# A change to a kernel

A Trainium2 kernel in Tile. Each change is traced through the code before it is run; then its result is given, and at the end why.

## The inputs

From the reference program:

~~~python
D_MODEL = 1024
BATCH = 1
SEQ = 1024
DEPTH = 1
CHUNK = 64
D_MIX = D_MODEL
N_GROUPS = 4
GW = D_MIX // N_GROUPS
HEAD_DIM = 64
N_HEADS_GROUP = GW // HEAD_DIM
ATTN_LEFT_CHUNKS = 8
N_BAND = ATTN_LEFT_CHUNKS + 1
REL_CLIP = 256
ATTN_SCALE = HEAD_DIM ** -0.5
NEG_INF = -1e30
RWKV_W_RANK = 32
RWKV_A_RANK = 32
RWKV_G_RANK = 64
RWKV_GN_EPS = HEAD_DIM * 1e-5
LRU_CONV = 4
LRU_C = 8.0
LRU_BLOCKS = N_HEADS_GROUP
LRU_BLOCK_DIM = GW // LRU_BLOCKS
ATTN_COLS = 3 * GW
HGRN_COLS = 4 * GW
RWKV_COLS = 3 * GW + RWKV_W_RANK + RWKV_A_RANK + RWKV_G_RANK
LRU_COLS = 2 * GW
D_IN = ATTN_COLS + HGRN_COLS + RWKV_COLS + LRU_COLS
MLP_HIDDEN = 4 * D_MODEL
RMS_EPS = 1e-6
kernel_name = 'hybrid_chunk_causal_block'
~~~

The reference program's inputs, by name, type and shape:

~~~text
x: float32 [1, 1024, 1024]
norm_mix_pre: float32 [1, 1024]
norm_mix_post: float32 [1, 1024]
norm_mlp_pre: float32 [1, 1024]
norm_mlp_post: float32 [1, 1024]
w_in: float32 [1, 1024, 3200]
w_out: float32 [1, 1024, 1024]
attn_rel_bias: float32 [1, 4, 513]
hgrn_lb_logits: float32 [1, 256]
hgrn_norm: float32 [1, 256]
rwkv_mu: float32 [1, 896]
rwkv_w0: float32 [1, 256]
rwkv_w2: float32 [1, 32, 256]
rwkv_a0: float32 [1, 256]
rwkv_a2: float32 [1, 32, 256]
rwkv_g2: float32 [1, 64, 256]
rwkv_k_k: float32 [1, 256]
rwkv_k_a: float32 [1, 256]
rwkv_r_k: float32 [1, 4, 64]
rwkv_ln_w: float32 [1, 256]
rwkv_ln_b: float32 [1, 256]
lru_conv_w: float32 [1, 4, 256]
lru_conv_b: float32 [1, 256]
lru_wa: float32 [1, 4, 64, 64]
lru_ba: float32 [1, 256]
lru_wx: float32 [1, 4, 64, 64]
lru_bx: float32 [1, 256]
lru_lambda: float32 [1, 256]
mlp_w1: float32 [1, 1024, 4096]
mlp_w2: float32 [1, 4096, 1024]
~~~

## The kernel

This version passes the check below. Parts that the changes do not touch are left out, as marked.

~~~python
import math
from contextlib import ExitStack
import concourse.bass as bass
import concourse.tile as tile
from concourse import mybir
from concourse._compat import with_exitstack
F32 = mybir.dt.float32
F32R = mybir.dt.float32r
BF16 = mybir.dt.bfloat16
I32 = mybir.dt.int32
AF = mybir.ActivationFunctionType
ALU = mybir.AluOpType
AX = mybir.AxisListType
MULT, ADD, SUB, MAX, MIN = ALU.mult, ALU.add, ALU.subtract, ALU.max, ALU.min
PSUM = bass.MemoryType.PSUM
DRAM = bass.MemoryType.DRAM
P = 128
D = 1024
SEQ = 1024
TH = 512
NK = 8
NHID = 32
NA, NB, NC, ND = 16, 11, 6, 3
NHI, NLO = 8, 9
PB = {"fm": 2, "pa": 2, "py": 1, "ph": 1}
CH = 64
RMS_EPS = 1e-6
GN_EPS = 64 * 1e-5
GELU_C = math.sqrt(2.0 / math.pi)
DECAY_C = math.exp(-0.5)
PRIO_UP = 200
NFILL = 4
NWR, NHL, NHO, NS1, NHL2, NHL3, NHO2, NR2, NXR, NJ = 4, 6, 2, 6, 12, 2, 6, 8, 4, 2
KORD = ((0, 1, 2, 3, 4, 5, 6, 7), (4, 5, 6, 7, 2, 3, 0, 1))
PO0 = (("fm", "fm", "pa", "pa"), ("fm", "fm", "pa", "pa"))
PO1 = (("fm", "fm", "pa", "pa"), ("py", "fm", "pa", "ph"))
NQ = NHID // 4
NTAIL = 2
ORDER = ("RALH", "RHAL")
PRIO = {"p1": 130, "R1": 200, "Rs00": 535, "Ah30": 730, "Rs11": 30, "Hq0": 400, "Ah11": 400, "At1": 400,
# ... lines 41 to 44 left out
LEVELS = (32, 16, 8, 4, 2, 1)
VEC = {}
# ... lines 47 to 51 left out
NVEC = _n
W_LO, W_K, W_R, W_V = 2560, 2048, 1792, 2304
H_Q, H_F, H_I, H_G = 768, 1024, 1280, 1536
A_Q, A_K, A_V = 0, 256, 512
L_X, L_G = 2688, 2944
def win_groups():
    fm = [W_LO, W_K, W_K + P, W_R, W_R + P, W_V, W_V + P, H_F, H_F + P, H_Q, H_Q + P]
    out = [(c, P) for c in fm]
    out += [(H_I, 256), (H_G, 256)]
    out += [(c, P) for c in (A_K, A_K + P, A_Q, A_Q + P)]
    out += [(A_V, 256)]
    out += [(c, P) for c in (L_X, L_X + P, L_G, L_G + P)]
    return out
@with_exitstack
def body(ctx: ExitStack, tc: tile.TileContext, A: dict, out: bass.AP, dbg=None, stop_after=None):
    nc = tc.nc
    V, S, G, T = nc.vector, nc.scalar, nc.gpsimd, nc.tensor
    const = ctx.enter_context(tc.tile_pool(name="const", bufs=1))
    dram = ctx.enter_context(tc.tile_pool(name="dram", bufs=1, space=DRAM))
    small = ctx.enter_context(tc.tile_pool(name="small", bufs=2))
    uid = [0]
    sec = ExitStack()
    def at(*key):
        sec.close()
        n = PRIO.get("".join(map(str, key)), 0)
        if n:
            sec.enter_context(tc.high_priority(offset=n))
    def nm(base):
        uid[0] += 1
        return f"{base}_{uid[0]}"
    def bank(name, tag="pa"):
        return psp.tile([P, 512], F32, tag=tag, name=nm(name), bufs=PB[tag])
    def bank2(name):
        return psp.tile([P, 2, 512], F32, tag="pb", name=nm(name), bufs=1)
    def load(name, shape, pool=const):
        t = pool.tile(shape, F32, tag=name, name=name)
        nc.sync.dma_start(t[:], A[name])
        return t
    vecs = const.tile([P, NVEC], F32, tag="vecs", name="vecs")
    ident = const.tile([P, P], F32, tag="ident", name="ident")
    ones = const.tile([P, P], F32, tag="ones", name="ones")
    G.memset(ones[:], 1.0)
    bcol = const.tile([P, 4], F32, tag="bcol", name="bcol")
# ... lines 95 to 98 left out
    warm = const.tile([P, 1], F32, tag="warm", name="warm")
    S.activation(warm[:], bcol[:, 0:1], AF.Sqrt)
    B_EPS, B_LN, B_4EPS, B_GN = (bcol[:, i:i + 1] for i in range(4))
    def vec(name, i=0):
        c = VEC[name] + i
        return vecs[:, c:c + 1]
    consts = {}
    def load_consts():
# ... lines 107 to 112 left out
        lm8 = keep.tile([P, 6 * CH], mybir.dt.uint8, tag="lm8", name="lm8")
        V.tensor_copy(lm8[:], lm)
        consts["lmask"] = lm8
        om = keep.tile([P, 25], F32, tag="om", name="om")
# ... lines 117 to 122 left out
    def wraw(src):
        raw = wpool[0].tile([P, 1024], F32, tag="wr", name=nm("wr"), bufs=2)
        nc.sync.dma_start(raw[:], src)
        return raw
    def wload(src, eng=None):
        return wparts(wraw(src), eng)
    def wparts(raw, eng=None):
        wp = wpool[0]
        hi = wp.tile([P, 1024], F32R, tag="wh", name=nm("wh"))
        S.copy(hi[:], raw[:])
        lo = wp.tile([P, 1024], F32R, tag="wl", name=nm("wl"))
        (eng or G).tensor_tensor(lo[:], raw[:], hi[:].bitcast(F32), SUB)
        return hi, lo
    def split(eng_lo, hi, lo, src, scale=None):
        S.copy(hi, src)
        eng_lo.tensor_tensor(lo, src, hi.bitcast(F32), SUB)
    part1 = ctx.enter_context(ExitStack())
    wpool = [part1.enter_context(tc.tile_pool(name="wp", bufs=2))]
    psp_ = ctx.enter_context(ExitStack())
    psp = psp_.enter_context(tc.tile_pool(name="psp", bufs=1, space=PSUM))
    hp = part1.enter_context(tc.tile_pool(name="hp", bufs=8))
    ma = part1.enter_context(tc.tile_pool(name="ma", bufs=2))
    right = ctx.enter_context(ExitStack())
    keep = right.enter_context(tc.tile_pool(name="keep", bufs=1, side="right"))
    mx = right.enter_context(tc.tile_pool(name="mx", bufs=2, side="right"))
    def u(name, dt=F32):
        return ma.tile([P, 512], dt, tag="ua", name=nm(name), bufs=NA)
    def u3(name, w, dt=F32):
        return ma.tile([P, 512 // w, w], dt, tag="ua", name=nm(name), bufs=NA)
    def ub(name, dt=F32):
        return mx.tile([P, 512], dt, tag="ub", name=nm(name), bufs=NB)
    def uc(name, dt=F32):
        return mx.tile([P, 512], dt, tag="uc", name=nm(name), bufs=NC)
    def ud(name, dt=F32):
        return mx.tile([P, 512], dt, tag="ud", name=nm(name), bufs=ND)
    def ub3(name, w, dt=F32):
        return mx.tile([P, 512 // w, w], dt, tag="ub", name=nm(name), bufs=NB)
    def w4(name, shape):
        return mx.tile(shape, F32, tag="w4", name=nm(name), bufs=2)
    early = {}
    lastc = keep.tile([P, 7], F32, name="lastc")
    x3c = [keep.tile([P, 3], F32, name=f"x3c{j}") for j in range(2)]
    hlast = [keep.tile([P, 1], F32, name=f"hlast{j}") for j in range(2)]
    kk = [keep.tile([P, SEQ], F32, name=f"kk{j}") for j in range(2)]
    vv = keep.tile([P, NK, 256], F32, name="vv")
    sp8 = keep.tile([P, 4], F32, name="sp8")
    zqs = [keep.tile([P, 4, 2, CH], F32, name=f"zq{i}") for i in range(2)]
    rs_ = [keep.tile([P, 4], F32, name=f"rs{i}") for i in range(2)]
    rb_ = [keep.tile([P, TH], F32, name=f"rb{i}") for i in range(2)]
    Sbds = [keep.tile([P, 2, P], F32, name=f"Sbd{i}") for i in range(2)]
    hS = [keep.tile([P, CH], F32, name=f"hS{j}") for j in range(2)]
# ... lines 174 to 178 left out
    x1d = dram.tile([SEQ, D], F32, name="x1d")
    mixd = [dram.tile([NK, P, TH], F32, name=f"mixd{i}") for i in range(2)]
    def parts_in(hf, k, h):
        hi = hp.tile([P, TH], F32R, tag="hh", name=nm("hh"), bufs=NHI)
        S.mul(hi[:], h[:], vec("g_pre", k))
        lo = hp.tile([P, TH], F32R, tag="hl", name=nm("hl"), bufs=NLO)
        V.scalar_tensor_tensor(lo[:], h[:], vec("g_pre", k), hi[:].bitcast(F32), MULT, SUB)
        return hi, lo
    def xload(hf, k, tile):
        h = tile([P, TH], F32, name=nm("xT"))
        nc.sync.dma_start(h[:], A["xT"][:, k, hf * TH:(hf + 1) * TH])
        return h
    def inv_rms(pss, rs):
        S.activation(rs[:], pss, AF.Sqrt, bias=B_EPS, scale=1.0 / D)
        V.reciprocal(rs[:], rs[:])
    def spread(hf):
        rb = bank("rb")
        for t in range(4):
            dg = small.tile([P, P], F32, tag="pdg", name=nm("pdg"))
            V.tensor_scalar(dg[:], ident[:], rs_[hf][:, t:t + 1], None, MULT)
            T.matmul(rb[:, t * P:(t + 1) * P], ones[:], dg[:], start=True, stop=True)
        S.copy(rb_[hf][:], rb[:])
    def prep0():
# ... lines 202 to 204 left out
        for k in range(NK):
            xs.append(xload(0, k, lambda s, d, name: hp.tile(s, d, tag="hl", name=name, bufs=NLO)))
            if k < 2:
                ws.append(wraw(wsrc[cols[k]][0]))
        nc.sync.dma_start(ident[:], A["ident"])
        for k, h in enumerate(xs):
            hs.append(parts_in(0, k, h))
            if k < 2:
# ... lines 213 to 217 left out
    def stats(hf):
        ss = small.tile([P, 4, 2], F32, tag="prs", name=nm("prs"))
        for t in range(4):
            for n in range(2):
                xt = ub("xsq")
                nc.sync.dma_start(xt[:], A["x"][hf * TH + t * P:hf * TH + (t + 1) * P, n * 512:(n + 1) * 512])
                S.activation(xt[:], xt[:], AF.Square, accum_out=ss[:, t, n:n + 1])
        V.tensor_tensor(rs_[hf][:], ss[:, :, 0], ss[:, :, 1], ADD)
        inv_rms(rs_[hf][:], rs_[hf])
    def prep1():
        hs = []
        for k in range(NK):
            h = xload(1, k, lambda s, d, name: hp.tile(s, d, tag="hl", name=name, bufs=NLO))
            hs.append(parts_in(1, k, h))
        return hs
    done = {}
    def proj_pair(hs, *cols):
        w = [early.pop(c) if c in early else wload(wsrc[c][0]) for c in cols]
        pss = [bank("fm", "fm") for _ in cols]
        for k in range(NK):
            for ps, (wh, wl) in zip(pss, w):
                mm_in(ps, wh, wl, hs, k)
        done.update(zip(cols, pss))
    def mm_in(ps, wh, wl, hs, k):
        hi, lo = hs[k]
        ks = slice(k * P, (k + 1) * P)
        T.matmul(ps[:], wh[:, ks], hi[:], start=(k == 0), stop=False, skip_group_check=True)
        T.matmul(ps[:], wl[:, ks], hi[:], start=False, stop=False, skip_group_check=True)
        T.matmul(ps[:], wh[:, ks], lo[:], start=False, stop=(k == NK - 1), skip_group_check=True)
    def proj_fm(hs, col):
        if col in done:
            return done.pop(col)
        wh, wl = wload(wsrc[col][0])
        ps = bank("fm", "fm")
        for k in range(NK):
            mm_in(ps, wh, wl, hs, k)
        return ps
    def proj_tm(hs, col):
        pss = [bank("tm", "fm") for _ in range(2)]
        for i, src in enumerate(wsrc[col]):
            wh, wl = wload(src)
            for t in range(4):
# ... lines 260 to 270 left out
    def c3(ap, t=CH):
        return ap.rearrange("p (c t) -> p c t", t=t)
    rw_state = {}
    def rwkv_shift(hf, ps, j, name):
# ... lines 275 to 281 left out
        if hf == 0:
            V.tensor_copy(xs[:, 0:1], tmp[:, 0:1])
            V.tensor_copy(lastc[:, j:j + 1], pc[:, TH - 1:TH])
        else:
            V.scalar_tensor_tensor(xs[:, 0:1], lastc[:, j:j + 1], vec("mu", j), tmp[:, 0:1], MULT, ADD)
        return xs
    def rwkv(hf, hs):
# ... lines 289 to 297 left out
        al, be, kt, rt, vt = [], [], [], [], []
        pbon = bank("pbon")
        lam = small.tile([P, 2, 8], F32, tag="lam", name=nm("lam"))
        for j in range(2):
            at("Rs", j, hf)
            pw = bank("pw")
            T.matmul(pw[:], lo2[0:32, j * P:(j + 1) * P], lot[0:32, :], start=True, stop=True)
            sg = u("sg")
            S.activation(sg[:], pw[:], AF.Tanh, scale=0.5, bias=om[:, 21 + j:22 + j])
            V.tensor_scalar(sg[:], sg[:], 0.5, 0.5, MULT, ADD)
            pa = bank("pa")
            T.matmul(pa[:], lo2[32:64, j * P:(j + 1) * P], lot[32:64, :], start=True, stop=True)
            a = u("aa")
# ... lines 311 to 313 left out
            E = u("E")
# ... lines 315 to 328 left out
            S.activation(sq[:], k[:], AF.Square, scale=vec("k_k", j))
            pss = bank("pss")
            for t in range(4):
                T.matmul(pss[:, 2 * t:2 * t + 2], sq[:, t * P:(t + 1) * P], consts["bones"][:],
                         start=True, stop=True)
            n2 = small.tile([P, 8], F32, tag="n2", name=nm("n2"))
            V.tensor_scalar(n2[:], pss[:, 0:8], 1e-24, None, MAX)
            V.reciprocal(n2[:], n2[:])
            pnb = bank("pnb")
            nb = u("nb")
            S.copy(nb[:].rearrange("p (n d) -> p n d", d=CH), n2[:].unsqueeze(2).to_broadcast([P, 8, CH]))
            for t in range(4):
                T.transpose(pnb[:, t * P:(t + 1) * P], nb[:, t * P:(t + 1) * P], ident[:])
# ... lines 342 to 345 left out
            V.scalar_tensor_tensor(a3[:, :, 1:CH], k3[:, :, 1:CH], om[:, 9 + j:10 + j], e3[:, :, 0:CH - 1], MULT, MULT)
            V.tensor_scalar(a3[:, :, 0:1], k3[:, :, 0:1], om[:, 9 + j:10 + j], None, MULT)
            S.copy(lam[:, j, :], e3[:, :, CH - 1])
            r = rwkv_shift(hf, proj_fm(hs, W_R + j * P), j, "xr")
            rk = k2
            G.tensor_tensor(rk[:], r[:], k2[:], MULT)
            rt_ = r
            V.tensor_tensor(rt_[:], r[:], E[:], MULT)
            for t in range(4):
                T.matmul(pbon[:, 4 * t + 2 * j:4 * t + 2 * j + 2], rk[:, t * P:(t + 1) * P],
                         consts["rkw"][:, 2 * j:2 * j + 2], start=True, stop=True)
            v = rwkv_shift(hf, proj_fm(hs, W_V + j * P), 4 + j, "xv")
            pv = bank("pv")
            for t in range(4):
                T.transpose(pv[:, t * P:(t + 1) * P], v[:, t * P:(t + 1) * P], ident[:])
            vj = u3("vt", P)
            S.copy(vj[:], pv[:].rearrange("p (t f) -> p t f", f=P))
            vt.append(vj)
            al.append(al_)
            be.append(be_)
            kt.append(kt_)
            rt.append(rt_)
        bon = small.tile([P, 16], F32, tag="bon", name=nm("bon"))
        S.copy(bon[:], pbon[:, 0:16])
        QUADS = ((0, 0), (1, 1), (0, 1), (1, 0))
        def half(i):
            return slice(64 * i, 64 * i + 64)
        at("Rc", hf)
        Ld, Lo = u3("Ld", 32), u3("Lo", 32)
        plt = bank2("plt")
        for ti in range(4):
            for j in range(2):
                o = half(2 * ti + j)
                for p, cc in QUADS:
                    csl = half(2 * ti + cc)
                    T.matmul(plt[half(cc), p, o], be[j][half(p), csl], al[j][half(p), csl], start=True, stop=True)
        p4 = plt[:].rearrange("q p (n t) -> q p n t", t=CH)
        for b in range(4):
            r = slice(32 * b, 32 * b + 32)
            cc = 32 * (b % 2)
            S.copy(Ld[r].rearrange("q (p n) t -> q p n t", p=2), p4[r, :, :, cc:cc + 32])
        for c in range(2):
            r = slice(64 * c, 64 * c + 32)
            S.copy(Lo[r].rearrange("q (p n) t -> q p n t", p=2), p4[r, :, :, 32:64])
        at("Ri", hf)
        d1 = dram.tile([64, 32, 32], F32, tag="d1", name=nm("d1"), bufs=2)
        d2 = dram.tile([2, 64, 32, 32], F32, tag="d2", name=nm("d2"), bufs=2)
        d1v = d1[:].rearrange("(n b) s t -> b s n t", b=4)
        for b in range(4):
            nc.sync.dma_start(d1v[b], Ld[32 * b:32 * b + 32, :, :])
        Lb = w4("Lb", [P, 32, 32])
        for q in range(2):
            nc.sync.dma_start(Lb[64 * q:64 * q + 64], d1[:])
        X = u3("X", 16)
        G.memset(X[:], 0.0)
        for q in range(2):
            xq = X[64 * q:64 * q + 64, 16 * q:16 * q + 16, :].rearrange("p r c -> p (r c)")
            G.memset(xq[:, 0:256:17], 1.0)
        tmpx = u("tmpx")
        for jj in range(31):
            nr, ncl = 31 - jj, min(jj + 1, 16)
            tv = tmpx[:, 0:nr * ncl].rearrange("p (r c) -> p r c", c=ncl)
            V.tensor_tensor(tv, Lb[:, jj, jj + 1:32].unsqueeze(2).to_broadcast([P, nr, ncl]),
                            X[:, jj, 0:ncl].unsqueeze(1).to_broadcast([P, nr, ncl]), MULT)
            V.tensor_tensor(X[:, jj + 1:32, 0:ncl], X[:, jj + 1:32, 0:ncl], tv, ADD)
        XTt = u3("XTt", 32)
        V.tensor_copy(XTt[:], X[:].rearrange("p r c -> p c r"))
        for q in range(2):
            pq = slice(64 * q, 64 * q + 64)
            nc.sync.dma_start(d2[0, :, :, 16 * q:16 * q + 16], X[pq])
            nc.sync.dma_start(d2[1, :, 16 * q:16 * q + 16, :], XTt[pq])
        XT = w4("XT", [P, 16, CH])
        X11 = u3("X11", 32)
        d2v = d2[:].rearrange("k (n b) s t -> k b s n t", b=4)
        for b in range(4):
            r = slice(32 * b, 32 * b + 32)
            cc = 32 * (b % 2)
            nc.sync.dma_start(XT[r, :, cc:cc + 32], d2v[1, b])
            if b % 2 == 0:
                nc.sync.dma_start(X11[r, :, :], d2v[0, b])
            else:
                G.memset(XT[r, :, 0:32], 0.0)
        p1 = bank("p1")
        p13 = p1[:].rearrange("p (n c) -> p n c", c=32)
        for n in range(16):
            for c in range(2):
                T.matmul(p13[64 * c + 32:64 * c + 64, n, :], Lo[64 * c:64 * c + 32, n, :],
                         X11[64 * c:64 * c + 32, n, :], start=True, stop=True)
        T1 = u3("T1", 32)
        for c in range(2):
            r = slice(64 * c + 32, 64 * c + 64)
            S.copy(T1[r], p13[r])
        p2 = bank("p2")
        p23 = p2[:].rearrange("p (n c) -> p n c", c=32)
        for n in range(16):
            for c in range(2):
                r = slice(64 * c + 32, 64 * c + 64)
                T.matmul(p23[64 * c:64 * c + 32, n, :], T1[r, n, :], XT[r, n, 32:64], start=True, stop=True)
        for c in range(2):
            r = slice(64 * c, 64 * c + 32)
            S.copy(XT[r, :, 32:64], p23[r])
        ysb = [u3("ysb", 256) for _ in range(2)]
        st = small.tile([P, 16, 6], F32, tag="st", name=nm("st"), bufs=1)
        mv = small.tile([P, 16, 2], F32, tag="mv", name=nm("mv"), bufs=1)
        for uu in range(2):
            for i in range(2):
                ti = 2 * uu + i
                at("Rk", ti, hf)
                tsl = slice(ti * P, (ti + 1) * P)
                coup = [u("coup") for _ in range(2)]
                pcp = bank2("pcp")
                for n, (lh, rh) in enumerate(((kt, al), (be, rt), (kt, rt))):
                    for j in range(2):
                        o = half(2 * n + j)
                        for p, cc in QUADS:
                            csl = half(2 * ti + cc)
                            T.matmul(pcp[half(cc), p, o], lh[j][half(p), csl], rh[j][half(p), csl], start=True, stop=True)
                for p in range(2):
                    v4 = lambda t: t.rearrange("q (n j t) -> q n j t", j=2, t=CH)
                    V.tensor_tensor(v4(coup[p][:, 0:6 * CH]), v4(pcp[:, p, 0:6 * CH]),
                                    consts["masks"][:].rearrange("q (n t) -> q n t", t=CH).unsqueeze(2)
                                    .to_broadcast([P, 3, 2, CH]), MULT)
                L2, Ab, Ak = ([[coup[p][:, half(2 * n + j)] for j in range(2)] for p in range(2)] for n in range(3))
                pbk = bank("pbk")
                for j in range(2):
                    T.transpose(pbk[:, j * P:(j + 1) * P], be[j][:, ti * P:(ti + 1) * P], ident[:])
                    T.transpose(pbk[:, (2 + j) * P:(3 + j) * P], kt[j][:, ti * P:(ti + 1) * P], ident[:])
                bk = u3("bk", P)
                S.copy(bk[:], pbk[:].rearrange("p (n f) -> p n f", f=P))
                py = bank("py", "py")
                Rs = mx.tile([P, 256], F32, tag="Rs", name=nm("Rs"), bufs=2)
                Us = mx.tile([P, 256], F32, tag="Us", name=nm("Us"), bufs=2)
                pc = bank("pc")
                pr, pu = pc[:, 0:256], pc[:, 256:512]
                for o, M in ((pr, L2), (py, Ak)):
                    for h in range(4):
                        j, p = h // 2, h % 2
                        for cc in range(2):
                            T.matmul(o[half(cc), half(h)], M[p][j][half(cc)], vt[j][half(cc), ti, half(p)],
                                     start=(h == 0), stop=False, skip_group_check=True)
                for cc in range(2):
                    c = 2 * ti + cc
                    r = slice(64 * cc, 64 * cc + 64)
                    csl = slice(c * CH, (c + 1) * CH)
                    Sbd = rw_state.get("S")
                    if Sbd is not None:
# ... lines 492 to 496 left out
                        SL = mx.tile([P, 2, P], F32, tag="SL", name=nm("SL"), bufs=1)
# ... lines 498 to 500 left out
                    for h in range(4):
                        j, p = h // 2, h % 2
                        n = 8 * p + 2 * ti + j
                        T.matmul(pu[r, 64 * h:64 * h + 64], XT[r, n, :], Rs[r, 64 * h:64 * h + 64],
                                 start=False, stop=True, skip_group_check=True)
                    S.copy(Us[r, :], pu[r, :])
                    psS = bank("psS")
                    for h in range(4):
                        j, p = h // 2, h % 2
# ... lines 510 to 517 left out
                    for p in range(2):
                        q = slice(64 * p, 64 * p + 64)
                        for j in range(2):
                            if Sbd is None:
                                V.tensor_scalar(Sn[q, j, q], psS[q, j * CH:(j + 1) * CH], lam[q, j, c:c + 1], None, MULT)
                            else:
                                V.scalar_tensor_tensor(Sn[q, j, q], psS[q, j * CH:(j + 1) * CH], lam[q, j, c:c + 1],
                                                       SL[q, j, q], MULT, ADD)
                    rw_state["S"] = Sn
                for h in range(4):
                    j, p = h // 2, h % 2
                    for cc in range(2):
                        T.matmul(py[half(cc), half(h)], Ab[p][j][half(cc)], Us[half(cc), half(h)],
                                 start=False, stop=True, skip_group_check=True)
                S.copy(ysb[uu][:, i, :], py[:, 0:256])
# ... lines 533 to 536 left out
        rstd = small.tile([P, 16], F32, tag="grs", name=nm("grs"), bufs=1)
        S.activation(rstd[:], mv[:, :, 1], AF.Sqrt, bias=B_GN)
        V.reciprocal(rstd[:], rstd[:])
        for uu in range(2):
            ns = slice(8 * uu, 8 * uu + 8)
            y = ysb[uu]
            y3 = y[:].rearrange("p t (h d) -> p (t h) d", d=CH)
            bv = u3("bv", 256)
            for j in range(2):
                G.tensor_tensor(bv[:, :, j * P:(j + 1) * P].rearrange("p t (h d) -> p t h d", d=CH),
                                vt[j][:, 2 * uu:2 * uu + 2, :].rearrange("p t (h d) -> p t h d", d=CH),
                                bon[:, ns].rearrange("p (t h) -> p t h", h=4)[:, :, 2 * j:2 * j + 2].unsqueeze(3)
                                .to_broadcast([P, 2, 2, CH]), MULT)
            G.tensor_tensor(bv[:], bv[:], consts["lnb"][:].unsqueeze(1).to_broadcast([P, 2, 256]), ADD)
            V.tensor_tensor(y3, y3, mv[:, ns, 0:1].to_broadcast([P, 8, CH]), SUB)
            V.tensor_tensor(y3, y3, rstd[:, ns].unsqueeze(2).to_broadcast([P, 8, CH]), MULT)
            V.tensor_tensor(y[:], y[:], consts["lnw"][:].unsqueeze(1).to_broadcast([P, 2, 256]), MULT)
            V.tensor_tensor(y[:], y[:], bv[:], ADD)
            pg = bank("pg")
            for i in range(2):
                t = 2 * uu + i
# ... lines 558 to 563 left out
    def to_mix(y, hf, f0, tile2k, ptag):
        for j in range(2):
            pm = bank("pm", ptag)
            for t in range(4):
                T.transpose(pm[:, t * P:(t + 1) * P], y[t // 2][:, t % 2, j * P:(j + 1) * P], ident[:])
            m = tile2k("mx")
            S.copy(m[:], pm[:])
            nc.sync.dma_start(mixd[hf][f0 + j], m[:])
    def hgrn(hf, hs):
# ... lines 573 to 575 left out
        kp = mx.tile([P, 2, 512], F32, tag="kp", name=nm("kp"), bufs=1)
# ... lines 577 to 594 left out
        for j in range(2):
            pq = proj_fm(hs, H_Q + j * P)
            q = ub("q")
            V.tensor_tensor(q[:], pq[:], rb_[hf][:], MULT)
            q2 = ub("q2")
            S.activation(q2[:], q[:], AF.Tanh, scale=0.5)
# ... lines 601 to 618 left out
        for j in range(2):
            key, cum, q2 = fq[j]
            at("Hz", j, hf)
            G.tensor_tensor(gg[j][:], gg[j][:],
                            consts["hnorm"][:, j * P:(j + 1) * P].unsqueeze(1).to_broadcast([P, 4, P]), MULT)
            att = [ub3("att", P) for _ in range(2)]
            for p in range(2):
                G.memset(att[p][:], 0.0)
            for li, h in enumerate(LEVELS):
                v4 = lambda t: t.rearrange("p (b two h) -> p b two h", two=2, h=h)
                z = ub("z")
                z4 = v4(z[:])
                if h > 1:
                    c4 = v4(cum[:])
                    ref = c4[:, :, 0, h - 1:h].to_broadcast([P, TH // (2 * h), h])
                    G.tensor_tensor(z4[:, :, 1, :], c4[:, :, 1, :], ref, SUB)
                    G.tensor_tensor(z4[:, :, 0, :], ref, c4[:, :, 0, :], SUB)
                    S.activation(z[:], z[:], AF.Exp)
                    V.tensor_tensor(z4[:, :, 0, :], z4[:, :, 0, :], v4(key)[:, :, 0, :], MULT)
                else:
                    G.tensor_tensor(z4[:, :, 1, :], v4(cum[:])[:, :, 1, :], v4(cum[:])[:, :, 0, :], SUB)
                    S.activation(z4[:, :, 1, :], z4[:, :, 1, :], AF.Exp)
                    G.tensor_copy(z4[:, :, 0, :], v4(key)[:, :, 0, :])
                zq = zqs[li % 2]
                for p in range(2):
                    r = slice(64 * p, 64 * p + 64)
                    up = lambda t: t[r].rearrange("p (t b two h) -> p t b two h", t=4, two=2, h=h)[:, :, :, 1, :]
                    V.tensor_tensor(zq[r, :, p, :].rearrange("p t (b h) -> p t b h", h=h), up(z), up(q2), MULT)
                pz = bank("pz", "ph")
                for t in range(4):
                    T.matmul(pz[:, t * P:(t + 1) * P], z[:, t * P:(t + 1) * P], zq[:, t, :, :].rearrange("p a b -> p (a b)"), start=True, stop=True)
                for p in range(2):
                    V.copy_predicated(att[p][:].rearrange("p t (b two h) -> p t b two h", two=2, h=h)[:, :, :, 1, :],
                                      lmask[:, li * CH:(li + 1) * CH].rearrange("p (b h) -> p b h", h=h).unsqueeze(1)
                                      .to_broadcast([P, 4, CH // h, h]),
                                      pz[:].rearrange("p (t c b h) -> p t c b h", t=4, c=2, h=h)[:, :, p])
            dq = ub("dq")
            G.tensor_tensor(dq[:], q2[:], key, MULT)
            pdt = bank("pdt", "ph")
            for t in range(4):
                T.matmul(pdt[:, 2 * t:2 * t + 2], dq[:, t * P:(t + 1) * P], consts["bones"][:], start=True, stop=True)
            dots = small.tile([P, 4, 2], F32, tag="dots", name=nm("dots"))
# ... lines 661 to 664 left out
            lamz = small.tile([P, 8], F32, tag="lamz", name=nm("lamz"))
# ... lines 666 to 668 left out
            ke = ub("ke")
            G.tensor_tensor(c3(ke[:]), c38[:, :, CH - 1:CH].to_broadcast([P, 8, CH]), c38, SUB)
            S.activation(ke[:], ke[:], AF.Exp)
            V.tensor_tensor(ke[:], ke[:], key, MULT)
            pke = bank("pke", "ph")
            for t in range(4):
                T.transpose(pke[:, t * P:(t + 1) * P], ke[:, t * P:(t + 1) * P], ident[:])
            ket = ub3("ket", P)
            S.copy(ket[:], pke[:].rearrange("p (t f) -> p t f", f=P))
            sall = ub3("sall", CH)
            for cc in range(2):
                pin = bank("pin", "ph")
                r = slice(64 * cc, 64 * cc + 64)
                for t in range(4):
                    for p in range(2):
                        ps_ = slice(64 * p, 64 * p + 64)
                        T.matmul(pin[ps_, t * CH:(t + 1) * CH], ket[r, t, ps_], iv[j][r, t, ps_], start=True, stop=True)
                S.copy(sall[:, cc::2, :], pin[:, 0:256].rearrange("p (t v) -> p t v", v=CH))
            for c in range(8):
                if c or hf:
                    prev = hS[j][:] if c == 0 else sall[:, c - 1, :]
                    V.scalar_tensor_tensor(sall[:, c, :], prev, lamz[:, c:c + 1], sall[:, c, :], MULT, ADD)
            o = ub3("o", P)
            for p in range(2):
                po = bank("po", "ph")
                r = slice(64 * p, 64 * p + 64)
                for t in range(4):
                    T.matmul(po[:, t * CH:(t + 1) * CH], att[p][:, t, :], iv[j][:, t, r], start=(t == 0), stop=False,
                             skip_group_check=True)
                for c in range(8):
                    st_ = hS[j][r, :] if c == 0 else sall[r, c - 1, :]
                    if c == 0 and hf == 0:
                        continue
                    t, cc = c // 2, c % 2
                    T.matmul(po[64 * cc:64 * cc + 64, t * CH:(t + 1) * CH], qe[r, c * CH:(c + 1) * CH], st_,
                             start=False, stop=True, skip_group_check=True)
                G.tensor_tensor(o[:, :, r], iv[j][:, :, r], dots[:, :, p:p + 1].to_broadcast([P, 4, CH]), MULT)
                V.tensor_tensor(o[:, :, r], po[:, 0:256].rearrange("p (t v) -> p t v", v=CH), o[:, :, r], ADD)
            G.tensor_copy(hS[j][:], sall[:, 7, :])
            sq = ub("osq")
            S.activation(sq[:].rearrange("p (t f) -> p t f", f=P), o[:], AF.Square)
            ms = small.tile([P, 8], F32, tag="hms", name=nm("hms"))
# ... lines 711 to 713 left out
            o3 = o[:].rearrange("p t (h v) -> p (t h) v", v=CH)
            V.tensor_tensor(o3, o3, ms[:].unsqueeze(2).to_broadcast([P, 8, CH]), MULT)
            V.tensor_tensor(o[:], o[:], gg[j][:], MULT)
            if dbg:
                dbg(f"yb{hf}{j}", o)
            pm = bank("pm", "ph")
            for t in range(4):
                T.transpose(pm[:, t * P:(t + 1) * P], o[:, t, :], ident[:])
# ... lines 722 to 724 left out
    def attention(hf, hs):
# ... lines 726 to 728 left out
        for j in range(2):
            pk = proj_fm(hs, A_K + j * P)
            V.tensor_tensor(kk[j][:, t0:t0 + TH], pk[:], rb_[hf][:], MULT)
            pq = proj_fm(hs, A_Q + j * P)
            q = ud("q")
            V.scalar_tensor_tensor(q[:], pq[:], 0.125, rb_[hf][:], MULT, MULT)
            qs.append(q)
        pv = proj_tm(hs, A_V)
        for t in range(4):
            S.mul(vv[:, 4 * hf + t, :], pv[t], rs_[hf][:, t:t + 1])
        for j in range(2):
            bias = mx.tile([P, 2, 640], F32, tag="bias", name=nm("bias"), bufs=1)
            for t in range(4):
# ... lines 742 to 745 left out
                b = 4 * hf + t
                nk = min(640, P * (b + 1))
                k0 = P * (b + 1) - nk
                w = 320 if nk == 640 else nk
                qsl = slice(t * P, (t + 1) * P)
                scs = [mx.tile([P, 640], F32, tag="sc", name=nm("sc"), bufs=2) for _ in range(2)]
                stat2 = small.tile([P, 2, 4], F32, tag="stat", name=nm("stat"), bufs=2)
                for pi in range(nk // w):
# ... lines 754 to 758 left out
                    for p in range(2):
                        stat = stat2[:, p, :]
                        V.tensor_tensor_reduce(
                            scs[p][:, pi * w:(pi + 1) * w], ps[:, p, 0:w],
                            bias[:, p, 640 - nk + pi * w:640 - nk + (pi + 1) * w],
                            scale=-1.0, scalar=3.0e38 if pi == 0 else stat[:, 0:1], op0=ADD, op1=MIN,
                            accum_out=stat[:, pi:pi + 1])
                nkb = nk // P
                g = (nkb + 1) // 2
                pts = []
                for p in range(2):
# ... lines 770 to 772 left out
                    pt = mx.tile([P, 5, P], F32, tag="pt", name=nm("pt"), bufs=2)
# ... lines 774 to 781 left out
                rn = mx.tile([P, P], F32, tag="rn", name=nm("rn"), bufs=3)
                S.copy(rn[:].rearrange("p (n d) -> p n d", d=CH), stat2[:, :, 3:4].to_broadcast([P, 2, CH]))
                pav = bank2("pav")
                T.transpose(pav[:, 1, 0:P], rn[:], ident[:])
                for kb in range(nkb):
                    for p in (1, 0):
                        r = slice(64 * p, 64 * p + 64)
                        hsl = slice(64 * (2 * j + p), 64 * (2 * j + p) + 64)
                        with tc.issue_after(m) if p == 0 else ExitStack():
                            m = T.matmul(pav[r, 0, 0:P], vv[:, k0 // P + kb, hsl], pts[p][:, kb, :], start=(kb == 0),
                                         stop=(kb == nkb - 1), skip_group_check=True).ins
# ... lines 793 to 795 left out
    def lru_setup():
        lam = consts["lam"][:]
        w = [keep.tile([P, 2], F32, name=f"lw{i}") for i in range(4)]
# ... lines 799 to 813 left out
    def lru(hf, hs):
# ... lines 815 to 817 left out
        cvp = mx.tile([P, 2, TH], F32, tag="cvp", name=nm("cvp"), bufs=1)
        for j in range(2):
# ... lines 820 to 831 left out
            for i in range(2):
                pg = bank("plg", "ph")
                T.matmul(pg[:], consts["lgate"][:, (2 * i + j) * P:(2 * i + j + 1) * P], cv, start=True, stop=True)
                g = uc("lg")
                if i == 0:
# ... lines 837 to 841 left out
                    V.scalar_tensor_tensor(g[:], g[:], 1.0, e[:], ADD, MULT)
                else:
                    S.activation(g[:], pg[:], AF.Tanh, scale=0.5, bias=om[:, 13 + j:14 + j])
                pgs.append(g)
# ... lines 846 to 855 left out
        for j in range(2):
            a, gi, sq = st[j]
            V.tensor_tensor(gi[:], gi[:], sq, MULT)
            V.tensor_tensor_scan(sq, a[:], gi[:], 0.0 if hf == 0 else hlast[j][:], MULT, ADD)
            if hf == 0:
                G.tensor_copy(hlast[j][:], sq[:, TH - 1:TH])
# ... lines 862 to 876 left out
    def out_load(hf, land=None):
        mhl = {}
        for k in KORD[hf]:
            m = land[k] if land else hp.tile([P, TH], F32, tag="hl", name=nm("mraw"), bufs=NLO)
            nc.sync.dma_start(m[:], mixd[hf][k])
            hi = hp.tile([P, TH], F32R, tag="hh", name=nm("mh"), bufs=NHI)
            lo = hp.tile([P, TH], F32R, tag="hl", name=nm("ml"), bufs=NLO)
            split(V, hi[:], lo[:], m[:])
            mhl[k] = (hi, lo)
        return mhl
    def out_mm(hf, mhl):
# ... lines 888 to 891 left out
        ss = small.tile([P, 4, 2], F32, tag="oss", name=nm("oss"))
        ys = {}
        for n in range(2):
            pss = [bank("po", tag) for tag in (PO1 if n else PO0)[hf]]
            for k2 in KORD[hf][::2]:
                k2 //= 2
                wh, wl = wload(A["wout"][n, k2], V if hf else G)
                for t in range(4):
                    for c in range(2):
# ... lines 901 to 913 left out
    def residual(hf, ys, ss):
        rs = small.tile([P, 4], F32, tag="ors", name=nm("ors"))
        V.tensor_tensor(rs[:], ss[:, :, 0], ss[:, :, 1], ADD)
        inv_rms(rs[:], rs)
        s2 = small.tile([P, 4, 2], F32, tag="oss", name=nm("oss"))
# ... lines 919 to 924 left out
        for t in range(4):
            r = slice(hf * TH + t * P, hf * TH + (t + 1) * P)
            for n in (1, 0):
# ... lines 928 to 930 left out
                V.scalar_tensor_tensor(y[:], y[:], rs[:, t:t + 1], gm[n][:], MULT, MULT)
                (V if n else G).tensor_tensor(y[:], y[:], xt[:], ADD)
                nc.sync.dma_start(x1d[r, ns], y[:])
                S.activation(xt[:], y[:], AF.Square, accum_out=s2[:, t, n:n + 1])
        r2 = small.tile([P, 4], F32, tag="mrs", name=nm("mrs"))
        V.tensor_tensor(r2[:], s2[:, :, 0], s2[:, :, 1], ADD)
        inv_rms(r2[:], r2)
        for t in range(4):
            for n in range(2):
                y = ys[t, n]
                if n:
                    V.tensor_scalar(y[:], y[:], r2[:, t:t + 1], None, MULT)
                else:
                    S.mul(y[:], y[:], r2[:, t:t + 1])
    def part2():
        right.close()
        pw1 = ctx.enter_context(tc.tile_pool(name="pw1", bufs=1, side="right", reuse_waits="tile"))
        ctx2 = ctx.enter_context(ExitStack())
        pb0 = ctx2.enter_context(tc.tile_pool(name="pb0", bufs=1, side="right", reuse_waits="tile"))
        raw0_ = ctx2.enter_context(ExitStack())
        praw0 = raw0_.enter_context(tc.tile_pool(name="praw0", bufs=1, side="right", reuse_waits="tile"))
        raw0 = [praw0.tile([P, TH], F32, name=f"raw0{k}") for k in range(NK)]
        B1 = [(pb0.tile([P, TH], F32R, name=f"b1h{k}"), pb0.tile([P, TH], F32R, name=f"b1l{k}")) for k in range(NK)]
        def raw(name):
            return pw1.tile([P, 1024], F32, tag="wr", name=nm(name), bufs=NWR)
        nhl = [0]
        hl2 = []
        def hl(name):
            nhl[0] += 1
            if hl2 and nhl[0] % (NHL + hl2[-1][1]) >= NHL:
                t = hl2[-1][0].tile([P, 2, 512], F32R, tag="hl2", name=nm(name), bufs=hl2[-1][1])
            else:
                t = pw1.tile([P, 2, 512], F32R, tag="hl", name=nm(name), bufs=NHL)
            return t
        def parts(src, name, eng):
            t = hl(name)
            S.copy(t[:, 0, :], src)
            eng.tensor_tensor(t[:, 1, :], src, t[:, 0, :].bitcast(F32), SUB)
            return t[:, 0, :], t[:, 1, :]
        hx = [[dram.tile([P, 2, 512], F32, name=f"hx{i}_{q}") for q in range(NQ)] for i in range(7)]
        tx = [[dram.tile([P, 2, 512], F32, name=f"tx{i}_{q}") for q in range(NQ)] for i in range(3)]
        def mm1(ps, w, b, start, stop):
            wh, wl = w
            for k in range(4):
                ks = slice(k * P, (k + 1) * P)
                bh, bl = b[k]
                T.matmul(ps[:], wh[:, ks], bh[:], start=(start and k == 0), stop=False, skip_group_check=True)
                T.matmul(ps[:], wh[:, ks], bl[:], start=False, stop=False, skip_group_check=True)
                T.matmul(ps[:], wl[:, ks], bh[:], start=False, stop=(stop and k == 3), skip_group_check=True)
        def relu2(dst, src):
            S.activation(dst, src, AF.Relu)
            S.activation(dst, dst, AF.Square)
        def ho(name):
            return pw1.tile([P, 512], F32, tag="ho", name=nm(name), bufs=NHO)
        def ho2(name):
            return psc.tile([P, 512], F32, tag="ho2", name=nm(name), bufs=NHO2)
        def put(p, i, h):
            nc.sync.dma_start(hx[i][p // 2][:, p % 2, :], h[:])
        def w2_sums(p):
            b = psc.tile([P, 3, 512], F32, tag="w2s", name=nm("w2s"), bufs=1)
            ps_ = slice(512 * (p % 2), 512 * (p % 2) + 512)
            b11, b12, b22 = (b[:, i, :] for i in range(3))
            for i, c in enumerate((0, 1, 3)):
                nc.sync.dma_start(b[:, i, :], A["w2"][c, p // 2][:, ps_])
            V.tensor_tensor(b22, b22, b12, SUB)
            V.tensor_tensor(b12, b12, b11, SUB)
            V.tensor_tensor(b11, b22, b11, ADD)
            for i, t in enumerate((b12, b11, b22)):
                nc.sync.dma_start(tx[i][p // 2][:, p % 2, :], t)
        def w1load(c):
            r = raw("w1")
            nc.sync.dma_start(r[:], A["w1"][c])
            return r
        def up_first(p):
            r0 = w1load(2 * p)
            w = [parts(r0[:, i * 512:(i + 1) * 512], "w11", G) for i in range(2)]
            a = bankm("pa_")
            mm1(a, w[0], B1[0:4], True, True)
            s1 = pw1.tile([P, 512], F32, tag="s1", name=nm("s1"), bufs=NS1)
            S.copy(s1[:], a[:])
            return r0, a, s1, w[1]
        def up_c11(p, a, w):
            mm1(a, w, B1[4:8], False, True)
            h = ho("ho")
            relu2(h[:], a[:])
            put(p, 0, h)
            return h
        def up_rest(p, r0, a, s1, w12):
# ... lines 1019 to 1027 left out
            s5 = psc.tile([P, 512], F32, tag="s5", name=nm("s5"), bufs=2)
# ... lines 1029 to 1033 left out
            s6 = psc.tile([P, 512], F32, tag="s6", name=nm("s6"), bufs=2)
# ... lines 1035 to 1041 left out
            if p >= NFILL:
                h11 = up_c11(p, a, w12)
            else:
                h11 = ho("ho")
                nc.sync.dma_start(h11[:], hx[0][p // 2][:, p % 2, :])
# ... lines 1047 to 1077 left out
        def h2t(ys, k, newbank):
            ps = newbank("h2")
            for t in range(4):
                T.transpose(ps[:, t * P:(t + 1) * P], ys[t, k // 4][:, (k % 4) * P:(k % 4 + 1) * P], ident[:])
            return ps
# ... lines 1083 to 1096 left out
        ps2 = ctx.enter_context(tc.tile_pool(name="ps2", bufs=1, space=PSUM, reuse_waits="tile"))
        def bankm(name):
            return ps2.tile([P, 512], F32, tag="m", name=nm(name), bufs=8)
        fst = []
        def fill(n):
            for p in range(0, n, 2):
                q = range(p, min(p + 2, n))
                for p in q:
                    fst.append(up_first(p))
                for p in q:
                    up_c11(p, fst[p][1], fst[p][3])
# ... lines 1108 to 1111 left out
        pb1 = pb1_.enter_context(tc.tile_pool(name="pb1", bufs=1, reuse_waits="tile"))
        Bt = [[(pb1.tile([P, TH], F32R, name=f"bt{i}h{k}"), pb1.tile([P, TH], F32R, name=f"bt{i}l{k}"))
# ... lines 1114 to 1116 left out
        praw1 = raw1_.enter_context(tc.tile_pool(name="praw1", bufs=1, reuse_waits="tile"))
        raw1 = [praw1.tile([P, TH], F32, name=f"raw1{k}") for k in range(NK)]
        def bsplit(i, k, src, eng):
            split(eng, Bt[i][k][0][:], Bt[i][k][1][:], src)
# ... lines 1121 to 1128 left out
        for k in kh:
            pt = h2t(y1, k, bankm)
            V.scalar_tensor_tensor(b11[k], pt[:], vec("g_mlp", k), b11[k], MULT, SUB)
            bsplit(1, k, b11[k], V if k % 2 else G)
            S.mul(b12[k], pt[:], vec("g_mlp", k))
        for k in kh:
            pt = h2t(y1, k + 4, bankm)
            V.scalar_tensor_tensor(b11[k], pt[:], vec("g_mlp", k + 4), b11[k], MULT, SUB)
            bsplit(2, k, b11[k], V if k % 2 else G)
            S.mul(b22[k], pt[:], vec("g_mlp", k + 4))
        for k in kh:
            V.tensor_tensor(b12[k], b22[k], b12[k], SUB)
            bsplit(3, k, b12[k], V if k % 2 else G)
        for k in kh:
            bsplit(0, k, b22[k], V if k % 2 else G)
        for k in kh:
            V.tensor_tensor(b11[k], b21[k], b11[k], SUB)
            bsplit(4, k, b11[k], V if k % 2 else G)
        at()
        raw1_.close()
        raw0_.close()
        psc = pb1_.enter_context(tc.tile_pool(name="psc", bufs=1, reuse_waits="tile"))
# ... lines 1151 to 1156 left out
        for p in range(2, NHID // 2):
            at("U", p)
            for _ in up_rest(p, *(fst[p] if p < NFILL else up_first(p))):
                pass
        at()
        ctx2.close()
        p2r, p2h, p2a = (ctx.enter_context(tc.tile_pool(name=f"p2{x}", bufs=1, reuse_waits="tile"))
                         for x in "rha")
        hl2.append((p2h, NHL2))
        gml = p2a.tile([P, D], F32, name="gml")
        c11, c12, c21, c22 = ([p2a.tile([P, 512], F32, name=f"c{n}{t}") for t in range(4)] for n in (11, 12, 21, 22))
        nraw = [0]
        def raw2(name):
            nraw[0] += 1
            if nraw[0] % (NWR + NR2) < NWR:
                return raw(name)
            return p2r.tile([P, 1024], F32, tag="wr2", name=nm(name), bufs=NR2)
        def load(src, name):
            r = raw2(name)
            nc.sync.dma_start(r[:], src)
            return r
        def split2(r, name):
            h, l = hl(name), hl(name)
            h_, l_ = (z[:].rearrange("p a b -> p (a b)") for z in (h, l))
            S.copy(h_, r[:])
            V.tensor_tensor(l_, r[:], h_.bitcast(F32), SUB)
            return h, l
        W2 = lambda c: (lambda q: load(A["w2"][c, q], "wb"))
        TX = lambda i: (lambda q: load(tx[i][q][:].rearrange("p a b -> p (a b)"), "wt"))
        def t4(q):
            r, r2 = W2(2)(q), TX(1)(q)
            V.tensor_tensor(r[:], r[:], r2[:], SUB)
            return r
        def mm2(banks, x, y, t, i, start, stop):
            (ah, al), (bh, bl) = x, y
            tsl = slice(t * P, (t + 1) * P)
            o = banks[t][:]
            T.matmul(o, ah[:, i, tsl], bh[:, i, :], start=start, stop=False, skip_group_check=True)
            T.matmul(o, ah[:, i, tsl], bl[:, i, :], start=False, stop=False, skip_group_check=True)
            T.matmul(o, al[:, i, tsl], bh[:, i, :], start=False, stop=stop, skip_group_check=True)
# ... lines 1197 to 1212 left out
        def whole(*a):
            for _ in product(*a):
                pass
        def four():
            return [bankm("q") for _ in range(4)]
        ss = small.tile([P, 8, 4], F32, tag="fss", name="fss", bufs=1)
        def square(src, r, j):
            junk = p2a.tile([P, 512], F32, tag="junk", name=nm("junk"), bufs=NJ)
            S.activation(junk[:], src, AF.Square, accum_out=ss[:, r, j:j + 1])
        def xres(r):
            xt = p2a.tile([P, 1024], F32, tag="xr", name=nm("x1r"), bufs=NXR)
            nc.sync.dma_start(xt[:], x1d[r * P:(r + 1) * P, :])
            return xt
        def finish(r, c, j, rs, xt):
            js = slice(j * 512, (j + 1) * 512)
            V.scalar_tensor_tensor(c[:], c[:], rs, xt[:, js], MULT, ADD)
            nc.sync.dma_start(out[r * P:(r + 1) * P, js], c[:])
# ... lines 1230 to 1287 left out
    def early_by(n):
        return tc.high_priority(offset=n) if n else ExitStack()
    for hf in range(2):
        if hf == 0:
# ... lines 1292 to 1294 left out
            for z in zqs + Sbds:
                G.memset(z[:], 0.0)
        else:
            with early_by(PRIO.get("p1", 0)):
                hs = prep1()
# ... lines 1300 to 1312 left out
def pack(inputs):
# ... lines 1314 to 1320 left out
    tiles = []
# ... lines 1322 to 1326 left out
    fm = lambda v: v.reshape(-1, P).T
# ... lines 1328 to 1360 left out
    g = np.zeros((P, 4, P), np.float32)
    for i, nme in enumerate(("lru_wa", "lru_wx")):
        w = f[nme][0]
        for j in range(2):
# ... lines 1365 to 1377 left out
def kernel(**inputs):
    import concourse.bacc as bacc
    from concourse.bass_utils import run_bass_kernel_spmd
    a = pack(inputs)
    nc = bacc.Bacc("TRN2", target_bir_lowering=False, num_devices=1)
    aps = {k: nc.dram_tensor(f"in_{k}_dram", v.shape, mybir.dt.from_np(v.dtype), kind="ExternalInput").ap()
           for k, v in a.items()}
    o = nc.dram_tensor("out_0_dram", (SEQ, D), F32, kind="ExternalOutput").ap()
    with tile.TileContext(nc) as tc:
        body(tc, aps, o)
    r = run_bass_kernel_spmd(nc, [{f"in_{k}_dram": v for k, v in a.items()}], core_ids=[0])
    return r.results[0]["out_0_dram"].reshape(1, SEQ, D)
~~~

## The check

Each version is built for the chip and then run in the instruction-level simulator with its race detector on. The run must end, and the outputs must be finite and agree with the reference within bounds. A version can fail by a data race, a semaphore race, a deadlock, NaN or inf, wrong values, a read of memory that it has not written, or a refusal by the build. The simulator fills memory that was never written with NaN and refuses most reads of bytes that still belong to an earlier tile. Tile gives a tile its slot at its first write; tiles of one tag take their slots in the order in which the code first writes them, while other ready work may be reordered; a deadlock over slots is found when the kernel is built.

## Change 1, to the kernel above

~~~diff
--- before.py
+++ after.py
@@ -388,43 +388,67 @@
             r = slice(64 * c, 64 * c + 32)
             S.copy(Lo[r].rearrange("q (p n) t -> q p n t", p=2), p4[r, :, :, 32:64])
         at("Ri", hf)
-        d1 = dram.tile([64, 32, 32], F32, tag="d1", name=nm("d1"), bufs=2)
-        d2 = dram.tile([2, 64, 32, 32], F32, tag="d2", name=nm("d2"), bufs=2)
-        d1v = d1[:].rearrange("(n b) s t -> b s n t", b=4)
+        d1 = dram.tile([P, 16, 16], F32, tag="d1", name=nm("d1"), bufs=2)
+        d2 = dram.tile([2, P, 16, 16], F32, tag="d2", name=nm("d2"), bufs=2)
+        d1v = d1[:].rearrange("(n b) s t -> b s n t", b=8)
+        d2v = d2[:].rearrange("k (n b) s t -> k b s n t", b=8)
+        for b in range(8):
+            c = 16 * (b % 2)
+            nc.sync.dma_start(d1v[b], Ld[16 * b:16 * b + 16, :, c:c + 16])
+        Lb = u3("Lb", 16)[:, 0:16, :]
+        nc.sync.dma_start(Lb, d1[:])
+        X2 = u3("X", 16)
+        X, XTt = X2[:, 0:16, :], X2[:, 16:32, :]
+        G.memset(X, 0.0)
+        G.memset(X.rearrange("p r c -> p (r c)")[:, 0:256:17], 1.0)
+        XT = w4("XT", [P, 16, CH])
+        X11, AB = u3("X11", 32), w4("AB", [P, 16, 48])
+        G.memset(XT[:], 0.0)
+        G.memset(X11[:], 0.0)
+        G.memset(AB[:, :, 16:32], 0.0)
+        tmpx = u("tmpx")
+        for jj in range(15):
+            nr, ncl = 15 - jj, jj + 1
+            tv = tmpx[:, 0:nr * ncl].rearrange("p (r c) -> p r c", c=ncl)
+            V.tensor_tensor(tv, Lb[:, jj, jj + 1:16].unsqueeze(2).to_broadcast([P, nr, ncl]),
+                            X[:, jj, 0:ncl].unsqueeze(1).to_broadcast([P, nr, ncl]), MULT)
+            V.tensor_tensor(X[:, jj + 1:16, 0:ncl], X[:, jj + 1:16, 0:ncl], tv, ADD)
+        V.tensor_copy(XTt, X.rearrange("p r c -> p c r"))
+        nc.sync.dma_start(d2[0], X)
+        nc.sync.dma_start(d2[1], XTt)
         for b in range(4):
-            nc.sync.dma_start(d1v[b], Ld[32 * b:32 * b + 32, :, :])
-        Lb = w4("Lb", [P, 32, 32])
-        for q in range(2):
-            nc.sync.dma_start(Lb[64 * q:64 * q + 64], d1[:])
-        X = u3("X", 16)
-        G.memset(X[:], 0.0)
-        for q in range(2):
-            xq = X[64 * q:64 * q + 64, 16 * q:16 * q + 16, :].rearrange("p r c -> p (r c)")
-            G.memset(xq[:, 0:256:17], 1.0)
-        tmpx = u("tmpx")
-        for jj in range(31):
-            nr, ncl = 31 - jj, min(jj + 1, 16)
-            tv = tmpx[:, 0:nr * ncl].rearrange("p (r c) -> p r c", c=ncl)
-            V.tensor_tensor(tv, Lb[:, jj, jj + 1:32].unsqueeze(2).to_broadcast([P, nr, ncl]),
-                            X[:, jj, 0:ncl].unsqueeze(1).to_broadcast([P, nr, ncl]), MULT)
-            V.tensor_tensor(X[:, jj + 1:32, 0:ncl], X[:, jj + 1:32, 0:ncl], tv, ADD)
-        XTt = u3("XTt", 32)
-        V.tensor_copy(XTt[:], X[:].rearrange("p r c -> p c r"))
-        for q in range(2):
-            pq = slice(64 * q, 64 * q + 64)
-            nc.sync.dma_start(d2[0, :, :, 16 * q:16 * q + 16], X[pq])
-            nc.sync.dma_start(d2[1, :, 16 * q:16 * q + 16, :], XTt[pq])
-        XT = w4("XT", [P, 16, CH])
-        X11 = u3("X11", 32)
-        d2v = d2[:].rearrange("k (n b) s t -> k b s n t", b=4)
-        for b in range(4):
-            r = slice(32 * b, 32 * b + 32)
-            cc = 32 * (b % 2)
-            nc.sync.dma_start(XT[r, :, cc:cc + 32], d2v[1, b])
+            r, r2 = slice(32 * b, 32 * b + 16), slice(32 * b + 16, 32 * b + 32)
+            c = 32 * (b % 2)
+            nc.sync.dma_start(AB[r, :, 0:16], d2v[0, 2 * b])
+            nc.sync.dma_start(AB[r, :, 32:48], d2v[1, 2 * b + 1])
+            nc.sync.dma_start(XT[r, :, c:c + 16], d2v[1, 2 * b])
+            nc.sync.dma_start(XT[r2, :, c + 16:c + 32], d2v[1, 2 * b + 1])
             if b % 2 == 0:
-                nc.sync.dma_start(X11[r, :, :], d2v[0, b])
-            else:
-                G.memset(XT[r, :, 0:32], 0.0)
+                nc.sync.dma_start(X11[r, :, 0:16], d2v[0, 2 * b])
+                nc.sync.dma_start(X11[r2, :, 16:32], d2v[0, 2 * b + 1])
+        quarters = [slice(32 * b, 32 * b + 16) for b in range(4)]
+        p0 = bank("p0")
+        p03 = p0[:, 0:256].rearrange("p (n c) -> p n c", c=16)
+        for n in range(16):
+            for r in quarters:
+                T.matmul(p03[r, n, :], Ld[r, n, 16:32], AB[r, n, 0:16], start=True, stop=True)
+        T0 = u3("T0", 16)
+        for r in quarters:
+            S.copy(T0[r, 0:16, :], p03[r])
+        pt_ = bank("p0")
+        p0t = pt_[:, 0:256].rearrange("p (n c) -> p n c", c=16)
+        p0n = pt_[:, 256:512].rearrange("p (n c) -> p n c", c=16)
+        for n in range(16):
+            for b, r in enumerate(quarters):
+                T.matmul(p0t[r, n, :], T0[r, n, :], AB[r, n, 32:48], start=True, stop=True)
+                if b % 2 == 0:
+                    T.matmul(p0n[32 * b:32 * b + 32, n, :], AB[r, n, 16:48], T0[r, n, :], start=True, stop=True)
+        for b, r in enumerate(quarters):
+            c = 32 * (b % 2)
+            S.copy(XT[r, :, c + 16:c + 32], p0t[r])
+            if b % 2 == 0:
+                r = slice(32 * b, 32 * b + 32)
+                V.tensor_tensor(X11[r, :, 0:16], p0n[r], X11[r, :, 0:16], ADD)
         p1 = bank("p1")
         p13 = p1[:].rearrange("p (n c) -> p n c", c=32)
         for n in range(16):
~~~

### Trace

1. The hunk in order.
- `d1`, `d2`: become [128,16,16] and [2,128,16,16], viewed as 16 n by 8 blocks.
- `Lb`: leaves tag `w4` for tag `ua`.
- `X`, `XTt`: share one `ua` tile. `X11` is still `ua`, but its first write moves before `tmpx`.
- `XT`, `AB`: the two `w4` tiles, both cleared whole or in part.
- The recursion: 15 trips on 16x16 blocks.
- DMAs from `d2` fill `AB`, `XT`, `X11`.
- Matmuls into two `pa` banks (`p0` twice), a new `ua` tile `T0`, and merges into `XT` and `X11`.

2. Do the block indices agree through `d1`? The write is `d1v[b] <- Ld[16 * b:16 * b + 16, :, c:c + 16]`. For b=0 it takes rows 0-15, columns 0-15. For b=3 it takes rows 48-63, columns 16-31. For b=7 it takes rows 112-127, columns 16-31. Each side is [16,16,16]. `Ld` keeps only the diagonal 32-blocks, so these are the diagonal 16-blocks. Block (n,b) is DRAM row 8n+b, and `nc.sync.dma_start(Lb, d1[:])` puts it on partition 8n+b. All 128 rows are written before the read, and Tile orders the DRAM dependency.

3. Does the recursion stay inside its tiles? `u3("X", 16)` is [128,32,16]. The diagonal slice 0:256:17 names 16 elements, the last at 255. At jj=0, nr=15 and ncl=1. At jj=7, nr=8 and ncl=8, so `tmpx` uses 64 of 512 elements. At jj=14, nr=1 and ncl=15, updating row 15. Row jj is final when it is read. `XTt` occupies rows 16-31, disjoint from `X`. The result is the lower-triangular inverse X, with X^T beside it.

4. Is the 32-block assembled correctly? For quadrant b, the first product has lhsT `Ld[r, n, 16:32]` (L[s,t], K=16, M=16) and rhs `AB[r, n, 0:16]` = X1, giving T0 = L21·X1. The next uses lhsT T0 and rhs `AB[r, n, 32:48]` = X2^T, giving T0^T·X2^T = X21^T, which belongs in `XT[r, :, c + 16:c + 32]`. The third uses lhsT `AB[r, n, 16:48]`: 16 zero columns, then X2^T. Its output rows 0-15 are zero and rows 16-31 are X21. Adding these to `X11[r, :, 0:16]` leaves X1 alone and fills the lower left. The values close.

5. Are all bytes written before reads? `AB` is read only on the 16-row quarters: columns 0:16 and 32:48 by DMA, 16:32 by memset. `XT` and `X11` are cleared whole before the DMAs. `T0` is read at n below 16, where it was copied. `p0n[r]` reads 32 rows, and M=32 wrote 32. `p03[r]` and `p0t[r]` read only the 16 written rows. No NaN source appears.

6. Do the PSUM writes interfere? The four quarters start at 0, 32, 64 and 96, and each output stays in its own quadrant. The Trainium skill's PSUM page reports the row-tile collision for one bank and one quadrant; AWS's wording there is stricter, naming the whole bank. Here each row tile has its own quadrant. Every new matmul has `start=True` and none accumulates, so clearing bits between `p0t` and `p0n` loses no data. The first `p0` bank is released by the copies into `T0`, which the second bank's matmuls need anyway; `pa` has two slots.

7. Are operands legal? Engine accesses start at multiples of 32. The offsets of 16 partitions occur only in DMAs. The vector add takes one PSUM input. `T.matmul` writes fp32. GpSimd touches only SBUF. Nothing is refused here.

8. Does `w4` have room? `XT` is 16·64·4 = 4096 B and `AB` is 3072 B, two tiles for two slots. The old `Lb` was 4096 B. In the second half both wait only for first-half users. It closes.

9. Does `ua` have room with `NA` = 16? Ten tiles must survive into `Rk`, assuming the hidden lines give each its own `ua` slot: `al`, `be`, `kt`, `rt`, `vt`, two each. `Ld` and `Lo` make 12. First writes then come in the order `Lb` (13), `X2` (14), `X11` (15, by `G.memset(X11[:], 0.0)`), `tmpx` (16). That is exactly full.

10. Can any of those leave before `tmpx` is written? `Ld` formerly left after the four DMAs to `d1`; it is now held until `T.matmul(p03[r, n, :], Ld[r, n, 16:32], ...)`, which needs `AB`, which needs `d2`, which needs the loop through `tmpx`. `Lb` and `X2` wait for the same loop. `X11` waits for the DMAs and `p1`. `Lo` waits for `p1`. None can be released first, and tag order keeps `X11` ahead of `tmpx`.

11. Is there a seventeenth `ua` tile? `lot` is read as `lot[0:32, :]` and `lot[32:64, :]`, 512 tokens wide. `W_LO` is a 128-column projection whose last 64 columns are the gate rank, and `pg = bank("pg")` opens the gate product after `Rk`. If the gate reads `lot` there, and `lot` comes from `u`, the count is 17. The allocation and the gate matmul are in left-out lines of `rwkv`, so this is not settled by printed code.

12. Would the old order fit with that extra tile? 11 kept, `Ld`, `Lo` and `X` make 14. `Ld` can leave after the `d1` DMAs, and `tmpx` and `XTt` then fit within 16. In `Rk`, 11 + two `ysb` + two `coup` + `bk` = 16. The constant 16 is thus consistent with a `ua`-resident `lot`, but does not prove it.

13. After `tmpx`, does `T0` fit? `Lb`, `X2` and `tmpx` are released by then without needing `T0`. Only the point before `tmpx` is critical.

14. Weighing. Arithmetic, layout, initialisation and PSUM use close. The one serious exposure is the slot cycle: six `ua` tiles held at once on top of ten visible survivors, with no spare, because `Ld` lives longer and `X11` is written early. One more persistent tile turns it into a cycle found at build time. The gate input `lot` is a likely one, though its tag is not visible. The forecast is a slot deadlock at `tmpx`, held with moderate confidence; should `lot` lie elsewhere, the sixteenth slot closes the matter and the version passes.

Verdict before the run: it deadlocks (chance of passing: 44 in 100).

### Result

The version deadlocked.

~~~text
DeadlockException: Deadlock detected!
Tile XT_576_3604 (needed by I-3607, InstMemset from kernel.py::406) is waiting for a slot of tag 'w4' of pool 'mx' (bufs=2); all of that tag's slots are held by AB_128_689, XT_126_687.
Tile bias_281_1994 (needed by I-1995, InstDMACopy from kernel.py::769) is waiting for a slot of tag 'bias' of pool 'mx' (bufs=1); all of that tag's slots are held by bias_240_1849.
Tile pdg_212_1598 (needed by I-1599, InstTensorScalarPtr from kernel.py::198) is waiting for a slot of tag 'pdg' of pool 'small' (bufs=2); all of that tag's slots are held by pdg_210_1592, pdg_211_1595.
Tile pcp_154_1115 (needed by I-1116, InstMatmult from kernel.py::486) is waiting for a slot of tag 'pb' of pool 'psp' (bufs=1); all of that tag's slots are held by pcp_142_997.
Tile tmpx_129_693 (needed by I-694, InstTensorTensor from kernel.py::413) is waiting for a slot of tag 'ua' of pool 'ma' (bufs=16); all of that tag's slots are held by Lb_124_682, Ld_119_631, Lo_120_632, X11_127_688, X_125_684, aa_57_327, aa_87_466, lot_51_313, sg_55_322, sg_85_461, vt_117_627, vt_83_457, xk_61_337, xk_95_507, xr_108_573, xr_74_403.
Tile fm_521_3296 (needed by I-3297, InstMatmult from kernel.py::244) is waiting for a slot of tag 'fm' of pool 'psp' (bufs=2); all of that tag's slots are held by fm_493_3173, fm_508_3231.
Tile wr_559_3501 (needed by I-3502, InstDMACopy from kernel.py::125) is waiting for a slot of tag 'wr' of pool 'wp' (bufs=2); all of that tag's slots are held by wr_539_3392, wr_552_3457.
Tile wh_540_3394 (needed by I-3395, InstTensorCopy from kernel.py::132) is waiting for a slot of tag 'wh' of pool 'wp' (bufs=2); all of that tag's slots are held by wh_519_3292, wh_526_3336.
If the tiles on a line above must be live at the same time, raise bufs= for their tag or give some of them another tag.
  line 1410, in kernel: with tile.TileContext(nc) as tc:
~~~

## Trying a fix

Steps 9 to 11 found it. The `tmpx` line lists `lot_51_313` among eleven survivors, plus `Ld`, `Lo`, `Lb`, `X` and `X11`: sixteen. Only `X11` need not precede the loop, so its clearing must move behind it. The `w4` line is not the root.

~~~diff
--- before.py
+++ after.py
@@ -405,5 +405,4 @@
         X11, AB = u3("X11", 32), w4("AB", [P, 16, 48])
         G.memset(XT[:], 0.0)
-        G.memset(X11[:], 0.0)
         G.memset(AB[:, :, 16:32], 0.0)
         tmpx = u("tmpx")
@@ -415,4 +414,5 @@
             V.tensor_tensor(X[:, jj + 1:16, 0:ncl], X[:, jj + 1:16, 0:ncl], tv, ADD)
         V.tensor_copy(XTt, X.rearrange("p r c -> p c r"))
+        G.memset(X11[:], 0.0)
         nc.sync.dma_start(d2[0], X)
         nc.sync.dma_start(d2[1], XTt)
~~~

Before the loop the count is eleven survivors, `Ld`, `Lo`, `Lb`, `X2` and `tmpx`, exactly 16. The loop frees `Lb` and `tmpx` without needing `X11`, which then takes a slot and is still cleared before its DMAs. `T0` and `T1` fit after `X2` leaves. No space total changes. The remaining risk is a fault in the untested merge or in small matmuls that the build stop hid, though layout and initialisation close on recount. Chance of passing: 88 in 100.

The patched version passed the check.

The patched version passed, so the order of first writes was the fault; it was not run on a chip. "Only `X11` need not precede the loop" is false: `Lo` is first read by the `p1` matmuls, so its copies could move too, holding `plt` longer. The patch cures the fault for the check and keeps the 16x16 recursion. It gives up clearing `X11` before or during the loop.

## Why change 1 failed

The check states the deciding rule: a tile takes its slot at its first write, in code order within a tag. That a slot is freed only after the last access is not stated there, but fits the list of holders. In the earlier kernel `Ld` ended with its copies to `d1`, `Lb` was in `w4`, and `X11` was first written after the loop, so `tmpx` was at most the fifteenth.

On a chip. The build stops while the instructions are being ordered, so no program exists and nothing reaches a chip.

The trace in hindsight. The forecast of a slot deadlock at `tmpx` was right, and steps 9 to 11 decided it. Step 9's `tmpx` as sixteenth was conditional on ten carried tiles; step 11 raised `lot` as the eleventh, inferred from the gate rank and the place of `pg`. The message settles that `lot` holds a `ua` slot there, and confirms the assumption of step 9 about the other ten. That the gate matmul is what keeps `lot` alive remains an inference, since that line is left out. Step 12's count for the old order with `lot` agrees with the message's carried tiles. Steps 4 to 7, on values, initialisation, PSUM and operands, agree with the pass of the patched version, which keeps those parts of the change.

To carry over. When a change makes an old tile be read later and writes a new tile of the same tag earlier, count every holder of that tag at the next first write, tiles needed after the section included, and ask which can be released without that write.
